# A change to a kernel

A Trainium2 kernel in raw Bass. Each change is traced through the code before it is run; then its result is given, and at the end why.

## The inputs

From the reference program:

~~~python
D_MODEL = 1024
BATCH = 1
SEQ = 512
DEPTH = 2
N_META = 16
EXPAND = 2
D_INNER = EXPAND * D_MODEL
N_A = DEPTH // 2
N_B = DEPTH - N_A
GLA_HEADS = 4
GLA_DK_TOTAL = D_INNER // 2
GLA_HEAD_K = GLA_DK_TOTAL // GLA_HEADS
GLA_HEAD_V = D_INNER // GLA_HEADS
GLA_GATE_RANK = 16
GLA_GATE_NORMALIZER = 16.0
GLA_CHUNK = 16
GLA_IN_COLS = 2 * GLA_DK_TOTAL + D_INNER + GLA_GATE_RANK + D_INNER
FOX_HEADS = 16
FOX_HEAD_DIM = D_INNER // FOX_HEADS
FOX_BLOCK = 128
FOX_IN_COLS = 2 * D_INNER
KV_COLS = 2 * D_INNER + FOX_HEADS
RMS_EPS = 1e-6
NEG_INF = -1e30
kernel_name = "gla_fox_yoco_meta_hybrid"
_drawn_inputs = setup_inputs
def setup_inputs(seed: int = 0) -> dict:
    key = jax.random.key(seed)
    ks = jax.random.split(key, 16)
    f32 = jnp.float32
    nrm = lambda k, shape, scale: jax.random.normal(k, shape, f32) * scale
    return {
        "x": nrm(ks[0], (BATCH, SEQ, D_MODEL), 1.0),
        "meta_tokens": nrm(ks[1], (N_META, D_MODEL), 1.0),
        "norm_g": 1.0 + nrm(ks[2], (DEPTH, D_MODEL), 0.02),
        "gla_w_in": nrm(ks[3], (N_A, D_MODEL, GLA_IN_COLS), D_MODEL ** -0.5),
        "gla_w_gate_up": nrm(ks[4], (N_A, GLA_GATE_RANK, GLA_DK_TOTAL), GLA_GATE_RANK ** -0.5),
        "gla_b_gate": nrm(ks[5], (N_A, GLA_DK_TOTAL), 0.02),
        "gla_head_norm_g": 1.0 + nrm(ks[6], (N_A, GLA_HEAD_V), 0.02),
        "gla_w_out": nrm(ks[7], (N_A, D_INNER, D_MODEL), 0.5 * D_INNER ** -0.5),
        "kv_norm_g": 1.0 + nrm(ks[8], (D_MODEL,), 0.02),
        "fox_w_kv": nrm(ks[9], (D_MODEL, KV_COLS), D_MODEL ** -0.5),
        "fox_b_forget": nrm(ks[10], (FOX_HEADS,), 0.02),
        "fox_w_in": nrm(ks[11], (N_B, D_MODEL, FOX_IN_COLS), D_MODEL ** -0.5),
        "fox_w_out": nrm(ks[12], (N_B, D_INNER, D_MODEL), 0.5 * D_INNER ** -0.5),
        "final_norm_g": 1.0 + nrm(ks[13], (D_MODEL,), 0.02),
    }
def setup_inputs(seed=0):
    import zlib
    import numpy as np
    out = dict(_drawn_inputs(seed))
    spreads = {}
    factors = {'norm_g': 4.274,
     'gla_b_gate': 8.0,
     'gla_head_norm_g': 8.0,
     'kv_norm_g': 8.0,
     'fox_b_forget': 8.0,
     'final_norm_g': 2.746}
    for name, (base, spread) in spreads.items():
        noise = np.random.default_rng([zlib.crc32(name.encode()), seed]).standard_normal(out[name].shape)
        drawn = base * np.exp(spread * noise) if base else spread * noise
        out[name] = __import__('jax').numpy.asarray(drawn.astype(out[name].dtype))
    for name, factor in factors.items():
        out[name] = (out[name] * factor).astype(out[name].dtype)
    return out
~~~

## The kernel

This version passes the check below. Parts that the changes do not touch are left out, as marked.

~~~python
import concourse.bass as bass
from concourse import mybir
from contextlib import ExitStack
F32 = mybir.dt.float32
F32R = mybir.dt.float32r
I32 = mybir.dt.int32
ALU = mybir.AluOpType
ACT = mybir.ActivationFunctionType
AX = mybir.AxisListType
P = 128
D_MODEL = 1024
D_INNER = 2 * D_MODEL
META = 16
SEQ = 512
T = META + SEQ
HALF = T // 2
KT = D_MODEL // P
# ... lines 18 to 20 left out
CH = 1024
GLA_HEADS = 4
GLA_DK, GLA_DV = D_INNER // 2 // GLA_HEADS, D_INNER // GLA_HEADS
CT, VT = GLA_DK // P, GLA_DV // P
# ... lines 25 to 29 left out
YT = D_INNER // P
EPS = 1e-6
LO_RING, HI_RING = 6, 4
# ... lines 33 to 37 left out
G_NORM0, G_KV, G_NORM1, G_FIN, B_GATE, G_HEAD, B_F, V_ALL = 0, 8, 16, 24, 32, 40, 44, 45
# ... lines 39 to 56 left out
EXPS = ["qd", "kd", "q32", "k32", "q64", "k64", "kb", "qb", "eb", "qm", "km"]
# ... lines 58 to 66 left out
R_HI, R_MID, R_LO, R_ALL = 0, 32, 64, 64 + META
ROOT_AT, CUM_AT = 272, 432
FIRST_STRIPS = ["Q00", "Q01", "K00", "K01", "V00", "R00", "V01", "R01"]
GP = [("w", 0), ("s", 0)] + [(x, h) for h in range(1, GLA_HEADS) for x in "qkvrws"]
GP_STRIPS = {"q": ("Q", 0, 1), "k": ("K", 0, 1), "v": ("V", 1, 0), "r": ("R", 1, 0), "w": ("V", 3, 2), "s": ("R", 3, 2)}
GP_BANK = {1: 2, 6: 2, 7: 2, 2: 3, 5: 0, 3: 0, 4: 1}
GP_ORDER = []
for _n in range(len(GP)):
# ... lines 75 to 81 stand in the diff
def gp_out_at(n, name):
    return len(GP_OUT) * n + (GP_OUT_W if GP[n][0] == "w" else GP_OUT).index(name) + 1
def pair_chunks(n):
    return [f"p{n:02d}{x}" for x in "aeb"]
def gla_jobs(h):
    first = ["Q00", "Q01", "K00", "G00", "G01", "K01", "V00", "R00", "X00", "V01", "R01"] if h == 0 else [f"A{h - 1}3", f"X{h}0"]
# ... lines 88 to 128 left out
    elif _job[0] in "XG" or _job in ("K00", "LOWF"):
# ... lines 130 to 146 left out
CHUNKS = (FIRST_STRIPS + [c for n in range(len(GP)) for c in pair_chunks(n)] + [f"W{d}{half}" for d in range(KT) for half in "ab"]
          + ["k0", "u00", "u01", "u02", "u03", "k1", "q0"] + [x for h in range(FOX_HEADS) for x in fox_chunks(h)]
          + [f"w{d}{half}" for d in range(3) for half in "ab"] + [f"s{p}{i}" for p in range(len(PAIRS)) for i in range(7)]
# ... lines 150 to 156 stand in the diff
PRODUCTS = (1, 5, 2, 6, 7, 4, 3)
def made(h, product):
    return len(GP_ORDER) + len(PRODUCTS) * (h - S0) + PRODUCTS.index(product) + 1
OUTPUTS = ("11", "n5", "m", "22", "21", "12")
def output(h, name):
    return len(GP_OUT) * len(GP) + len(OUTPUTS) * (h - S0) + OUTPUTS.index(name) + 1
# ... lines 163 to 172 left out
def two(ap):
    return ap.rearrange("p (h n) -> p h n", h=2)
def program(nc, xT, consts, vecs, w_low, w_up, w_all, w_f, out, rows_out):
    with ExitStack() as c:
        def sb(name, shape, dt=F32, on=c):
            return on.enter_context(nc.sbuf_tensor(name, shape, dt))
        def sem(name):
            return c.enter_context(nc.semaphore(name))
        psum = c.enter_context(nc.psum_tensor("psum", [P, 8 * BANK], F32))
        cst = sb("cst", [P, C_ALL])
        vec = sb("vec", [P, V_ALL])
        eps_all = sb("eps", [P, NBLK + 3])
        eps, eps_q = eps_all[:, 0:1], eps_all[:, NBLK + 2:NBLK + 3]
        with ExitStack() as one:
            hT = sb("hT", [P, KT, T], F32, one)
        with ExitStack() as one:
            tl = sb("tl", [P, KT, T], F32R, one)
# ... lines 190 to 192 left out
        with ExitStack() as one:
            y = sb("y", [P, YT, T], F32, one)
            raw = sb("raw", [P, LO_RING, CH], F32, one)
        y_lo = sb("y_lo", [P, YT, T], F32R)
        w_lo = sb("w_lo", [P, LO_RING, CH], F32R)
        w_hi = sb("w_hi", [P, HI_RING, CH], F32R)
# ... lines 199 to 202 left out
        acc = sb("acc", [P, T])
        with ExitStack() as one:
            rstd = sb("rstd", [P, T], F32, one)
        rstd_lo = sb("rstd_lo", [P, T], F32R)
        rtok = sb("rtok", [P, NBLK + 1])
        f_raw = sb("f_raw", [P, KT, RANK])
# ... lines 209 to 215 stand in the diff
                x_raw = sb("x_raw", [P, KT, T], F32, two_)
            xl = sb("xl", [P, KT, T], F32R, one)
            q = sb("q", [P, CT, T], F32, one)
            k_ = sb("k", [P, CT, T], F32, one)
            b_ = sb("b", [P, CT, T], F32, one)
            s1 = sb("s1", [P, CT, T], F32, one)
            s2 = sb("s2", [P, CT, T], F32, one)
            qj = sb("qj", [P, CT, QJ_ALL], F32, one)
            kb = sb("kb", [P, CT, SEQ], F32, one)
            qd = sb("qd", [P, CT, SEQ], F32, one)
# ... lines 226 to 290 left out
        def part_of(x, k, t):
            return x[:, k * KT // 2:(k + 1) * KT // 2, t * HALF:(t + 1) * HALF]
        sums_raw = [y[:, 4 + 2 * n:6 + 2 * n, :].rearrange("p a n -> p (a n)").rearrange("p (k n) -> p k n", n=HALF) for n in range(4)]
        GP_X = {1: (part_of(xh, 0, 0), part_of(xl, 0, 0)), 2: (part_of(xh, 1, 0), part_of(xl, 1, 0)), 3: (part_of(xh, 1, 1), part_of(xl, 1, 1)),
                5: (th[:, 0], part_of(tl, 0, 0)), 6: (th[:, 1], part_of(tl, 0, 1)), 7: (th[:, 2], part_of(tl, 1, 0)),
# ... lines 296 to 309 stand in the diff
        def pair_to(n):
            x, h = GP[n]
# ... lines 312 to 345 left out
        def bank(b, c0=0, c1=BANK, p0=0, p1=P):
            return psum[p0:p1, b * BANK + c0:b * BANK + c1]
        def halves(b, rows=P):
            return psum[0:rows, b * BANK:(b + 2) * BANK].rearrange("p (h n) -> p h n", h=2)[:, :, 0:HALF]
        def slot(job):
            return PLACE[job]
# ... lines 352 to 368 left out
        w_loaded = [sem(f"w_loaded{n}") for n in range(LO_RING)]
        ones_loaded = sem("ones_loaded")
        first_loaded, first_hi, half_lo = (sem(n) for n in ("first_loaded", "first_hi", "half_lo"))
        vec_loaded, low_loaded, cst_loaded, up_loaded, f_loaded, stored = (
            sem(n) for n in ("vec_loaded", "low_loaded", "cst_loaded", "up_loaded", "f_loaded", "stored"))
        hi_made, lo_made = sem("hi_made"), sem("lo_made")
        job_done, half_done, sums_done, score_done, rtok_done, prob_done = (
            sem(n) for n in ("job_done", "half_done", "sums_done", "score_done", "rtok_done", "prob_done"))
        xh_made, xl_made, squared, added, rooted, rstd_made, rtok_made = (
            sem(n) for n in ("xh_made", "xl_made", "squared", "added", "rooted", "rstd_made", "rtok_made"))
        low_made, zeroed, stack_zeroed, g_stack_zeroed, glow_copied, glow_summed, glow_hi, glow_lo, up_hi, up_lo, up_stacked = (
# ... lines 380 to 389 stand in the diff
            sem(n) for n in ("h_made", "zh_made", "zl_made", "x2g_made", "x2_normed", "x2h_made", "x2l_made"))
        t_made, thi_made, tlo_made, sum_made, s1hi_made, s1lo_made, prod_done = (
            sem(n) for n in ("t_made", "thi_made", "tlo_made", "sum_made", "s1hi_made", "s1lo_made", "prod_done"))
        copied, out_made, y_kept, y_back = (sem(n) for n in ("copied", "out_made", "y_kept", "y_back"))
        sq_made, acc_made = sem("sq_made"), sem("acc_made")
# ... lines 395 to 454 left out
        def wait_chunk_used(eng, n):
            name = CHUNKS[n]
            if name[0] == "p":
                eng.wait_ge(prod_done, GP_AT[({"a": 2, "e": 3, "b": 4}[name[3]], int(name[1:3]))])
            elif name[0] == "u":
                g, part = int(name[1]), int(name[2])
                if part < VH - 1:
                    eng.wait_ge(u_used, (VH - 1) * g + part + 1)
                else:
                    eng.wait_ge(job_done, JOB[f"u{g}"] + 1)
            elif name[0] in "rqe" and strassen(int(name[1:])):
                eng.wait_ge(prod_done, made(int(name[1:]), {"r": 2, "e": 3, "q": 4}[name[0]]))
            elif name[0] == "s":
                eng.wait_ge(prod_done, tail_made(int(name[1]), ("n1", "n", "m1", "m", "5", "6", "3")[int(name[2])]))
            elif name[0] not in "Ww":
                eng.wait_ge(job_done, JOB[name] + 1)
            elif name[2] == "b":
                eng.wait_ge(job_done, JOB[name[0:2]] + 1)
            else:
                eng.wait_ge(half_done, int(name[1]) + 1 if name[0] == "W" else KT + 1 + min(int(name[1]), 3))
        def done(eng, job):
            eng.wait_ge(job_done, JOB[job] + 1)
        block = c.enter_context(nc.Block())
        @block.sync
        def _(sp):
            def load(n):
                if n >= LO_RING:
                    wait_chunk_used(sp, n - LO_RING)
                sp.dma_start(raw[:, n % LO_RING, :], w_all[AT[CHUNKS[n]]]).then_inc(w_loaded[n % LO_RING], 16)
# ... lines 484 to 493 left out
            load(3)
            sp.dma_start(f_raw[:], w_f).then_inc(f_loaded, 16)
            sp.wait_ge(up_hi, 1)
            sp.wait_ge(g_stack_zeroed, 1)
            for r in (R_HI, R_MID):
# ... lines 499 to 504 stand in the diff
                else:
                    sp.wait_ge(g_cum, CT * GLA_HEADS + 1)
                    sp.dma_start(sums, fb).then_inc(sums_kept, 16)
                    sp.wait_ge(sums_kept, 16)
# ... lines 509 to 518 left out
            for n in range(4, len(CHUNKS)):
# ... lines 520 to 537 left out
                if n == back:
                    sp.wait_ge(prod_done, made(NS - 1, PRODUCTS[-1]))
                    sp.wait_ge(y_kept, 16 * (NS - 1))
                    for h in range(NS - 1):
                        sp.dma_start(y[:, h, 0:SEQ], y_keep[h]).then_inc(y_kept if h < YT // 2 else y_back, 16)
                if n == CHUNK[f"r{FOX_HEADS - 1}"] + LO_RING:
                    done(sp, f"r{FOX_HEADS - 1}")
# ... lines 545 to 551 stand in the diff
                sp.dma_start(out[:, d:d + 2, :], hT[:, d:d + 2, META:META + HS]).then_inc(stored, 16)
            for b in range(2):
                sp.wait_ge(row_dve, b + 1)
                sp.dma_start(rows_out[b * BLK:(b + 1) * BLK, BANK:2 * BANK], t_rows[b][1]).then_inc(stored, 16)
            sp.wait_ge(stored, 16 * (KT // 2 + 2))
            sp.wait_ge(stored_act, 16 * 2)
        @block.gpsimd
        def _(pool):
# ... lines 560 to 566 left out
            def first_weight_sums():
# ... lines 568 to 570 left out
                s2, s4 = raw[:, e % LO_RING, 0:CH // 2], raw[:, e % LO_RING, CH // 2:CH]
# ... lines 572 to 580 left out
            def later_weight_sums(h):
# ... lines 582 to 584 left out
                s2, s4 = raw[:, e % LO_RING, 0:CH // 2], raw[:, e % LO_RING, CH // 2:CH]
                pool.wait_ge(sum_made, 4 * i + 2)
                wait_chunk_used(pool, e - LO_RING)
                nc.gpsimd.tensor_tensor(s2, s1_raw[:], w11, ALU.add).then_inc(sum_made, 1)
                pool.wait_ge(sum_made, 4 * i + 3)
# ... lines 590 to 674 stand in the diff
                if h + 1 < FOX_HEADS:
# ... lines 676 to 679 left out
        def _(act):
            def split(n):
# ... lines 682 to 684 left out
                if name[0] == "s" and name[2] in "456":
                    i = int(name[2]) - 4
                    act.wait_ge(sum_made, tail_sum(int(name[1]), (1, 3, 4)[i]))
                    wait_chunk_used(act, n - HI_RING)
                    nc.scalar.activation(w_hi[:, n % HI_RING, 0:SW], s_raw[:, i], ACT.Copy).then_inc(hi_made, 1)
                    return
# ... lines 691 to 700 stand in the diff
                    act.wait_ge(w_loaded[n % LO_RING], 16 * LOADS[n])
                    if name[0] == "q" and strassen(int(name[1:])):
                        act.wait_ge(sum_made, 4 * (int(name[1:]) - S0) + 2)
                if n >= HI_RING:
                    wait_chunk_used(act, n - HI_RING)
# ... lines 706 to 760 left out
            for r in (R_HI, R_LO):
                nc.scalar.activation(g_stack[r:r + RANK, :], glow, ACT.Copy).then_inc(glow_hi, 1)
            def gate_abs(h, t):
                done(act, f"G{h}{t}")
# ... lines 765 to 777 stand in the diff
                done(act, f"V{h}{v}")
                if 4 * h + v >= 2:
                    done(act, f"X{h}{v - 2}" if v >= 2 else f"X{h - 1}{v + 2}")
                nc.scalar.activation(two(gvt2[v % 2]), halves(slot(f"V{h}{v}")), ACT.Copy).then_inc(vt_made, 1)
# ... lines 782 to 875 left out
            def y_high(h):
                act.wait_ge(score_done, GLA_HEADS)
                for i in range(4 * h, 4 * h + 4):
                    act.wait_ge(yn_made, i + 1)
                    nc.scalar.activation(y_hi[:, i, :], y[:, i, :], ACT.Copy).then_inc(yhi_made, 1)
            def keep(n, i):
# ... lines 882 to 907 stand in the diff
# ... lines 908 to 916 left out
# ... lines 917 to 927 stand in the diff
# ... lines 928 to 931 left out
                    token_sums_high(3)
# ... lines 933 to 1303 left out
        def _(dve):
            def split(n):
                if n >= len(CHUNKS):
                    return
# ... lines 1308 to 1314 stand in the diff
                        wait_chunk_used(dve, n - LO_RING)
                        nc.vector.tensor_tensor(w_lo[:, n % LO_RING, 0:SW], s_raw[:, i - 4], w_hi[:, n % HI_RING, 0:SW].bitcast(F32), ALU.subtract).then_inc(lo_made, 1)
# ... lines 1317 to 1329 left out
            def tt(out, a, b, op, made):
                nc.vector.tensor_tensor(out, a, b, op).then_inc(made, 1)
# ... lines 1332 to 1383 left out
            dve.wait_ge(rstd_made, 1)
# ... lines 1385 to 1397 stand in the diff
                dve.wait_ge(g_log, h + 1)
                nc.vector.tensor_tensor_scan(b_[:, t, :], reset, s2[:, t, :], 0.0, ALU.mult, ALU.add).then_inc(g_cum, 1)
# ... lines 1400 to 1403 left out
            def exped(h, name):
# ... lines 1405 to 1426 left out
            def mul_qd(h):
                queries_made(h)
                exped(h, "qd")
                tt(qd[:], qd[:], q[:, :, 0:SEQ], ALU.mult, whole_made)
# ... lines 1431 to 1456 left out
            def muls_far(h):
                keys_made(h)
                tt(kb[:], kb[:], k_[:, :, 0:SEQ], ALU.mult, whole_made)
# ... lines 1460 to 1502 left out
            def gla_scores_lo(h):
                if h:
                    done(dve, f"A{h - 1}3")
                for n, (src, c0, c1, rows) in enumerate(((bank(4, 0, 400), 0, 400, P), (bank(5, 0, 400), 400, 800, P),
# ... lines 1507 to 1509 left out
                    lo = g_lo[:, c0:c1] if rows == P else g_hi[R_MID:R_MID + META, c0:c1]
# ... lines 1511 to 1537 left out
            def y_low(h):
                for i in range(4 * h, 4 * h + 4):
                    dve.wait_ge(yhi_made, i + 1)
                    tt(y_lo[:, i, :], y[:, i, :], y_hi[:, i, :].bitcast(F32), ALU.subtract, ylo_made)
            def first_low(n):
                if n == len(GP):
# ... lines 1544 to 1565 stand in the diff
                    done(dve, f"X{h - 1}{3 if name[0] == '1' else 2}")
                elif x == "w":
                    done(dve, f"X{h}{1 if name[0] == '1' else 0}")
                elif x == "r":
                    dve.wait_ge(y_made, 4 * h - (0 if name[0] == "1" else 1))
                elif x == "s":
# ... lines 1572 to 1586 stand in the diff
                    dve.wait_ge(glow_hi, 1)
                    dve.wait_ge(glow_summed, 4)
                    tt(g_stack[R_MID:R_MID + RANK, :], glow, g_stack[R_HI:R_HI + RANK, :].bitcast(F32), ALU.subtract, glow_lo)
# ... lines 1590 to 1602 left out
                    gate_sum(0, 1)
# ... lines 1604 to 1631 stand in the diff
                    pair_out(n - 1, "12")
# ... lines 1633 to 1635 left out
                    pair_out(n, "11")
# ... lines 1637 to 1642 stand in the diff
                    pair_low(n + 1, "a")
                    pair_low(n + 1, "e")
                    n = pair("k", h)
                    pair_out(n - 1, "12")
# ... lines 1647 to 1654 stand in the diff
                    pair_low(n + 1, "e")
                    difs_last(h)
                    n = pair("v", h)
                    pair_out(n - 1, "12")
                    pair_low(n, "b")
# ... lines 1660 to 1665 stand in the diff
                    pair_low(n + 1, "e")
                    mul_qj(h)
                    half_inverse(h - 1, 0)
                    n = pair("r", h)
                    pair_out(n - 1, "12")
                    pair_low(n, "b")
                    pair_out(n, "11")
# ... lines 1673 to 1680 stand in the diff
                    pair_low(n + 1, "e")
                n = pair("w", h)
                if h:
                    gla_mask(h)
# ... lines 1685 to 1698 stand in the diff
                    y_low(0)
                n = pair("s", h)
# ... lines 1701 to 1704 left out
                    y_low(1)
# ... lines 1706 to 1711 stand in the diff
                pair_out(n, "11")
                pair_low(n, "b")
                first_low(n + 1)
                if h + 1 < GLA_HEADS:
# ... lines 1716 to 1721 stand in the diff
                pair_low(n + 1, "a")
            split(CHUNK["W0b"])
            pair_out(len(GP) - 1, "12")
# ... lines 1725 to 2222 left out
        def _(pe):
# ... lines 2224 to 2387 left out
            def gla_transposed(h, v):
                if h == 0 and v < 2:
                    pe.wait_ge(vt_made, v + 1)
                else:
                    pe.wait_ge(out_made, gp_out_at(pair("v" if v < 2 else "w", h), "12" if v % 2 else "21"))
                if h + 1 == GLA_HEADS and v == 1:
                    pe.wait_ge(glo_made, 5 * h + 5)
                transposed(f"X{h}{v}", gvt2[v % 2])
# ... lines 2396 to 2402 stand in the diff
                    pe.wait_ge(half_lo, n + 2)
# ... lines 2404 to 2417 stand in the diff
                    else:
                        pe.wait_ge(vt_made, 2)
                        pe.wait_ge(strip_made, 6)
                elif product == 6:
                    pe.wait_ge(copied, 3 * n + 1)
                elif product == 7:
                    pe.wait_ge(copied, 3 * n + 2)
                elif product == 3:
                    pe.wait_ge(out_made, gp_out_at(n, "22"))
                elif n:
                    pe.wait_ge(out_made, gp_out_at(n - 1, {2: "11", 5: "12", 4: "21"}[product]))
                x = GP_X[product]
# ... lines 2430 to 2436 stand in the diff
            for h in range(GLA_HEADS):
# ... lines 2438 to 2814 left out
def kernel(x, meta_tokens, norm_g, gla_w_in, gla_w_gate_up, gla_b_gate, gla_head_norm_g, gla_w_out, kv_norm_g,
# ... lines 2816 to 2832 left out
    for name in LOADED:
# ... lines 2834 to 2838 left out
        elif name[0] in "Ww":
            half_rows = name[-1] == "b"
            chunks.append(rows(wo1 if name[0] == "W" else wo2, CH * half_rows, KT, n * P, P))
        elif name[0] in "QKVRp":
# ... lines 2843 to 2849 stand in the diff
            chunks.append(strip(w1, base + (h * per_head + t) * P))
# ... lines 2851 to 2856 left out
    vec = np.zeros((P, V_ALL), np.float32)
# ... lines 2858 to 2873 left out
    ins = {
        "xT": tokens.T.reshape(KT, P, T).transpose(1, 0, 2),
        "consts": cst,
        "vecs": vec,
        "w_low": strip(w1, o_low, RANK).reshape(P, KT, RANK),
        "w_up_": arr(gla_w_gate_up)[0],
# ... lines 2880 to 2886 stand in the diff
    rows_out = nc.dram_tensor("rows_out", (HS, D_MODEL), F32, kind="ExternalOutput").ap()
# ... lines 2888 to 2891 left out
~~~

## The check

Each version is built for the chip and then run in the instruction-level simulator with its race detector on. The run must end, and the outputs must be finite and agree with the reference within bounds. A version can fail by a data race, a semaphore race, a deadlock, NaN or inf, wrong values, a read of memory that it has not written, or a refusal by the build. The simulator fills memory that was never written with NaN and refuses most reads of bytes that still belong to an earlier tile.

## Change 1, to the kernel above

~~~diff
--- before.py
+++ after.py
@@ -75,7 +75,7 @@
     GP_ORDER += [(1, _n)] + ([(3, _n - 1)] if _n else []) + [(p, _n) for p in (2, 6, 5, 7, 4)]
 GP_ORDER += [(3, len(GP) - 1)]
 GP_AT = {x: i + 1 for i, x in enumerate(GP_ORDER)}
-X_NORMED = 2 * KT
+T_AT = {0: 1, 2: 2, 1: 3, 3: 4}
 GP_OUT, GP_OUT_W = ("11", "22", "21", "12"), ("22", "21", "11", "12")
 def pair(x, h):
     return GP.index((x, h))
@@ -150,7 +150,7 @@
           + [f"w{KT - 1}{half}" for half in "ab"])
 CHUNK = {c: n for n, c in enumerate(CHUNKS)}
 def loaded(c):
-    return c[0] != "e" and not (c[0] == "s" and c[2] in "456") and not (c[0] == "p" and c[3] == "e")
+    return c[0] != "e" and not (c[0] == "s" and c[2] in "456")
 LOADED = [c for c in CHUNKS if loaded(c)]
 AT = {c: n for n, c in enumerate(LOADED)}
 LOADS = [sum(loaded(CHUNKS[m]) for m in range(n % LO_RING, n + 1, LO_RING)) for n in range(len(CHUNKS))]
@@ -209,7 +209,10 @@
         f_w = sb("f_w", [P, KT, RANK])
         zeros = sb("zeros", [P, P])
         th = sb("th", [P, 3, KT // 2, HALF], F32R)
-        u1, u2, u3 = (sb(f"u{n}", [P, HALF]) for n in (1, 2, 3))
+        u3 = sb("u3", [P, HALF])
+        with ExitStack() as one:
+            s1_odd = sb("s1_odd", [P, CH // 2], F32, one)
+        s1_odd_lo = sb("s1_odd_lo", [P, CH // 2], F32R)
         with ExitStack() as one:
             xh = sb("xh", [P, KT, T], F32R, one)
             with ExitStack() as two_:
@@ -296,14 +299,14 @@
                 4: (part_of(xh, 0, 1), part_of(tl, 1, 1))}
         def four(ap):
             return ap.rearrange("p (k n) -> p k n", n=P)
-        xs1 = slice(HALF, HALF + P), slice(HALF + P, HALF + 2 * P)
-        gs1_hi = xl[:, 0:KT // 2, xs1[1]]
+        gs1_hi = xl[:, 0:2, HALF:HALF + 2 * P]
+        u1, u2 = x_raw[:, 2, HALF:T], x_raw[:, 3, HALF:T]
         def gs1(n):
             if n == 0:
-                return four(y[:, 3, 0:CH // 2]), four(y_lo[:, 3, 0:CH // 2])
+                return y[:, 3, 0:CH // 2], y_lo[:, 3, 0:CH // 2]
             if n % 2:
-                return x_raw[:, 0:KT // 2, xs1[0]], xl[:, 0:KT // 2, xs1[0]]
-            return four(rstd[:, 0:CH // 2]), four(rstd_lo[:, 0:CH // 2])
+                return s1_odd[:], s1_odd_lo[:]
+            return rstd[:, 0:CH // 2], rstd_lo[:, 0:CH // 2]
         def pair_raw(n, x):
             c = raw[:, CHUNK[f"p{n:02d}{x}"] % LO_RING, :]
             return c[:, 0:CH // 2], c[:, CH // 2:CH]
@@ -380,10 +383,11 @@
             sem(n) for n in ("low_made", "zeroed", "stack_zeroed", "g_stack_zeroed", "glow_copied", "glow_summed", "glow_hi", "glow_lo", "up_hi", "up_lo", "up_stacked"))
         strip_made, vt_made, silu_made, vhi_made, vlo_made = (
             sem(n) for n in ("strip_made", "vt_made", "silu_made", "vhi_made", "vlo_made"))
-        gsum_made = sem("gsum_made")
-        xn_made, bhi_made, blo_made, pool_lo, whole_made = (sem(n) for n in ("xn_made", "bhi_made", "blo_made", "pool_lo", "whole_made"))
-        g_abs, g_exp, g_ln, g_min, g_log, g_cum, dif_made, exp_made, mul_made = (
-            sem(n) for n in ("g_abs", "g_exp", "g_ln", "g_min", "g_log", "g_cum", "dif_made", "exp_made", "mul_made"))
+        s1_loaded = [sem(f"s1_loaded{n}") for n in range(2)]
+        s1_sum, s3_sum, s2_sum = (sem(n) for n in ("s1_sum", "s3_sum", "s2_sum"))
+        xn_made, whole_made = (sem(n) for n in ("xn_made", "whole_made"))
+        g_act, g_min, g_log, g_cum, dif_made, exp_made, mul_made = (
+            sem(n) for n in ("g_act", "g_min", "g_log", "g_cum", "dif_made", "exp_made", "mul_made"))
         masked, ghi_made, glo_made, hsq_made, hacc_made, y_made, yn_made, yhi_made, ylo_made = (
             sem(n) for n in ("masked", "ghi_made", "glo_made", "hsq_made", "hacc_made", "y_made", "yn_made", "yhi_made", "ylo_made"))
         h_made, zh_made, zl_made, x2g_made, x2_normed, x2h_made, x2l_made = (
@@ -499,6 +503,22 @@
                 sp.dma_start(up_stack[r:r + RANK, :].bitcast(F32), up_h.bitcast(F32)).then_inc(up_stacked, 16)
             sp.wait_ge(up_lo, 1)
             sp.dma_start(up_stack[R_LO:R_LO + RANK, :].bitcast(F32), up_l.bitcast(F32)).then_inc(up_stacked, 16)
+            def load_pair(m):
+                n, x = int(CHUNKS[m][1:3]), CHUNKS[m][3]
+                if x == "a":
+                    load(m)
+                    if n == 1:
+                        done(sp, "R01")
+                    elif n == 2:
+                        sp.wait_ge(strip_made, 6)
+                        sp.wait_ge(xn_made, KT)
+                        sp.wait_ge(s1_sum, 16)
+                    elif n:
+                        sp.wait_ge(prod_done, GP_AT[(5, n - 2)])
+                    sp.dma_start(gs1(n)[0], w_all[AT[f"p{n:02d}b"], :, 0:CH // 2]).then_inc(s1_loaded[n % 2], 16)
+                elif x == "b":
+                    load(m)
+                    load(m - 1)
             def spread_sums(h):
                 if h:
                     sp.wait_ge(biased, NBLK * h)
@@ -545,7 +565,9 @@
                     sp.wait_ge(zhi_made, YT // 2 + 1)
                     for r in range(2 * QR):
                         sp.dma_start(yr[:, r, :], y_keep[r]).then_inc(y_back, 16)
-                if loaded(CHUNKS[n]):
+                if CHUNKS[n][0] == "p":
+                    load_pair(n)
+                elif loaded(CHUNKS[n]):
                     load(n)
             for d in range(0, KT, 2):
                 sp.wait_ge(final_made, d // 2 + 1)
@@ -590,85 +612,29 @@
                 nc.gpsimd.tensor_tensor(s4, s2, w12, ALU.add).then_inc(sum_made, 1)
             def ptt(out, a, b, op, made):
                 nc.gpsimd.tensor_tensor(out, a, b, op).then_inc(made, 1)
-            pool.wait_ge(vec_loaded, 16)
-            pool.wait_ge(xl_made, KT)
-            done(pool, "LOW")
-            for k in range(KT):
-                pool.wait_ge(squared, k + 1)
-                nc.gpsimd.tensor_scalar(hT[:, k, :], hT[:, k, :], vec[:, G_NORM0 + k:G_NORM0 + k + 1], 1.0, ALU.mult, ALU.mult).then_inc(xn_made, 1)
-            pool.wait_ge(rstd_made, 1)
-            for k in range(KT):
-                pool.wait_ge(xn_made, k + 1)
-                ptt(hT[:, k, :], hT[:, k, :], rstd[:], ALU.mult, xn_made)
-            b11, b12, b21, b22 = (part_of(hT, k, t) for k in range(2) for t in range(2))
-            pool.wait_ge(xn_made, X_NORMED)
-            pool.wait_ge(glow_hi, 2)
-            pool.wait_ge(glow_lo, 1)
-            pool.wait_ge(up_stacked, 16 * 3)
-            ptt(sums_raw[0], b12, b11, ALU.subtract, xn_made)
-            pool.wait_ge(xn_made, X_NORMED + 1)
-            ptt(sums_raw[1], b22, sums_raw[0], ALU.subtract, xn_made)
-            ptt(sums_raw[2], b22, b12, ALU.subtract, xn_made)
-            pool.wait_ge(xn_made, X_NORMED + 2)
-            ptt(sums_raw[3], sums_raw[1], b21, ALU.subtract, xn_made)
-            def pool_low(n):
-                if n == 0:
-                    pool.wait_ge(bhi_made, 1)
-                    ptt(part_of(tl, 0, 1), sums_raw[1], th[:, 1].bitcast(F32), ALU.subtract, pool_lo)
-                    return
-                pool.wait_ge(bhi_made, 6 + n - 1)
-                if n == 1:
-                    ptt(part_of(xl, 1, 1), b22, part_of(xh, 1, 1).bitcast(F32), ALU.subtract, pool_lo)
-                else:
-                    pool.wait_ge(pool_lo, 2)
-                    ptt(part_of(tl, 1, 1), sums_raw[3], part_of(xh, 0, 1).bitcast(F32), ALU.subtract, pool_lo)
             def pair_sums(n):
-                a11, a12 = (four(x) for x in pair_raw(n, "a"))
-                s3, a22 = (four(x) for x in pair_raw(n, "b"))
-                s2, s4 = (four(x) for x in pair_raw(n, "e"))
-                s1_, s1l = gs1(n)
-                for x in "ab":
-                    m = CHUNK[f"p{n:02d}{x}"]
-                    pool.wait_ge(w_loaded[m % LO_RING], 16 * LOADS[m])
-                if n == 1:
-                    done(pool, "R01")
-                elif n == 2:
-                    pool.wait_ge(strip_made, 6)
-                elif n > 2:
-                    pool.wait_ge(prod_done, GP_AT[(5, n - 2)])
-                ptt(s1_, s3, a22, ALU.add, gsum_made)
-                pool.wait_ge(gsum_made, 4 * n + 1)
-                ptt(s3, a11, s3, ALU.subtract, gsum_made)
-                wait_chunk_used(pool, CHUNK[f"p{n:02d}e"] - LO_RING)
-                pool.wait_ge(gsum_made, 4 * n + 2)
-                ptt(s2, a22, s3, ALU.subtract, gsum_made)
-                pool.wait_ge(gsum_made, 4 * n + 3)
-                ptt(s4, a12, s2, ALU.subtract, gsum_made)
-                if n == 0:
-                    pool_low(0)
-                pool.wait_ge(s1hi_made, n + 1)
-                ptt(s1l, s1_, gs1_hi.bitcast(F32), ALU.subtract, s1lo_made)
-            def head_rows(h):
-                pool.wait_ge(rstd_made, h + 2)
-                pool.wait_ge(y_made, 4 * h + 4)
-                for i in range(4 * h, 4 * h + 4):
-                    ptt(y[:, i, :], y[:, i, :], acc[:], ALU.mult, yn_made)
-            def whole_mul(h, to, by, x, exped):
-                pool.wait_ge(exp_made, h * len(EXPS) + EXPS.index(exped) + 1)
-                pool.wait_ge(out_made, gp_out_at(pair(x, h), "12"))
-                ptt(to, to, by[:, :, 0:SEQ], ALU.mult, whole_made)
+                a, e, b = (CHUNK[f"p{n:02d}{x}"] for x in "aeb")
+                from_a, from_b = (w_all[AT[f"p{n:02d}{x}"]] for x in "ab")
+                s1_ = gs1(n)[0]
+                s2 = raw[:, e % LO_RING, 0:CH // 2]
+                s4 = raw[:, e % LO_RING, CH // 2:CH]
+                s3 = raw[:, b % LO_RING, 0:CH // 2]
+                pool.wait_ge(s1_loaded[n % 2], 16 * (n // 2 + 1))
+                pool.dma_start(s1_, from_b[:, CH // 2:CH], accum_op=ALU.add).then_inc(s1_sum, 16)
+                pool.wait_ge(w_loaded[b % LO_RING], 16 * LOADS[b])
+                if n:
+                    pool.wait_ge(s3_sum, 16 * n)
+                pool.dma_start(s3, from_a[:, 0:CH // 2], accum_op=ALU.add).then_inc(s3_sum, 16)
+                pool.wait_ge(w_loaded[e % LO_RING], 16 * LOADS[e])
+                if n:
+                    pool.wait_ge(s2_sum, 48 * n)
+                pool.dma_start(s4, from_a[:, 0:CH // 2], accum_op=ALU.add).then_inc(s2_sum, 16)
+                pool.wait_ge(s1_sum, 16 * (n + 1))
+                pool.wait_ge(s2_sum, 48 * n + 16)
+                pool.dma_start(s2, s1_, accum_op=ALU.add).then_inc(s2_sum, 16)
+                pool.dma_start(s4, s1_, accum_op=ALU.add).then_inc(s2_sum, 16)
             for n in range(len(GP)):
-                x, h = GP[n]
-                if h and x == "r":
-                    whole_mul(h, qd[:], q, "q", "qd")
-                elif h and x == "w":
-                    whole_mul(h, kb[:], k_, "k", "kb")
                 pair_sums(n)
-                if n == 0:
-                    pool_low(1)
-                    pool_low(2)
-                if h and x == "s":
-                    head_rows(h - 1)
             mask_sums(0)
             first_weight_sums()
             for h in range(FOX_HEADS):
@@ -691,10 +657,11 @@
                 if name[0] == "s" and name[2] == "0":
                     act.wait_ge(sum_made, tail_sum(int(name[1]), 2))
                 if name[0] == "p":
-                    if name[3] == "a":
-                        act.wait_ge(w_loaded[n % LO_RING], 16 * LOADS[n])
-                    else:
-                        act.wait_ge(gsum_made, 4 * int(name[1:3]) + {"b": 2, "e": 4}[name[3]])
+                    act.wait_ge(w_loaded[n % LO_RING], 16 * LOADS[n])
+                    if name[3] == "b":
+                        act.wait_ge(s3_sum, 16 * (int(name[1:3]) + 1))
+                    elif name[3] == "e":
+                        act.wait_ge(s2_sum, 48 * (int(name[1:3]) + 1))
                 elif name[0] == "e":
                     act.wait_ge(sum_made, 4 * (int(name[1:]) - S0 + 1))
                 else:
@@ -765,13 +732,13 @@
                 if h:
                     act.wait_ge(mul_made, (h - 1) * len(MULS) + MULS.index("qj0") + 1)
                 col = B_GATE + h * CT + t
-                nc.scalar.activation(two(s1[:, t, :]), halves(slot(f"G{h}{t}")), ACT.Abs, bias=vec[:, col:col + 1]).then_inc(g_abs, 1)
+                nc.scalar.activation(two(s1[:, t, :]), halves(slot(f"G{h}{t}")), ACT.Abs, bias=vec[:, col:col + 1]).then_inc(g_act, 1)
             def gate_exp(h):
-                act.wait_ge(g_abs, 2 * h + 2)
-                nc.scalar.activation(s1[:], s1[:], ACT.Exp, scale=-1.0).then_inc(g_exp, 1)
+                act.wait_ge(g_act, 4 * h + 2)
+                nc.scalar.activation(s1[:], s1[:], ACT.Exp, scale=-1.0).then_inc(g_act, 1)
             def gate_log(h):
-                act.wait_ge(g_exp, h + 1)
-                nc.scalar.activation(s1[:], s1[:], ACT.Ln, bias=1.0).then_inc(g_ln, 1)
+                act.wait_ge(g_act, 4 * h + 3)
+                nc.scalar.activation(s1[:], s1[:], ACT.Ln, bias=1.0).then_inc(g_act, 1)
             def dif(h, name):
                 act.wait_ge(dif_made, h * len(DIFS) + DIFS.index(name) + 1)
             def gla_value(h, v):
@@ -882,26 +849,26 @@
                 act.wait_ge(prod_done, GP_AT[((1, 6, 7)[i], n)])
                 if n:
                     act.wait_ge(out_made, gp_out_at(n - 1, ("11", "12", "21")[i]))
-                nc.scalar.activation((u1, u2, u3)[i][:], bank(GP_BANK[1], 0, HALF), ACT.Copy).then_inc(copied, 1)
+                nc.scalar.activation((u1, u2, u3[:])[i], bank(GP_BANK[1], 0, HALF), ACT.Copy, scale=(1.0, 1.0, -1.0)[i]).then_inc(copied, 1)
             def s1_high(n):
                 if n == len(GP):
                     return
-                act.wait_ge(gsum_made, 4 * n + 1)
+                act.wait_ge(s1_sum, 16 * (n + 1))
                 if n:
                     act.wait_ge(prod_done, GP_AT[(5, n - 1)])
                 else:
                     done(act, "R01")
-                nc.scalar.activation(gs1_hi, gs1(n)[0], ACT.Copy).then_inc(s1hi_made, 1)
+                nc.scalar.activation(gs1_hi, two(gs1(n)[0]), ACT.Copy).then_inc(s1hi_made, 1)
             def pair_high(n, x):
                 split(CHUNK[f"p{n:02d}{x}"] if n < len(GP) else CHUNK["W0a" if x == "a" else "W0b"])
             def token_sums_high(n):
-                act.wait_ge(xn_made, X_NORMED + n + 1)
+                act.wait_ge(xn_made, KT + T_AT[n])
                 if n == 3:
-                    nc.scalar.activation(part_of(xh, 0, 1), sums_raw[3], ACT.Copy).then_inc(bhi_made, 1)
-                else:
-                    nc.scalar.activation(th[:, n], sums_raw[n], ACT.Copy).then_inc(bhi_made, 1)
+                    nc.scalar.activation(part_of(xh, 0, 1), sums_raw[3], ACT.Copy).then_inc(xh_made, 1)
+                else:
+                    nc.scalar.activation(th[:, n], sums_raw[n], ACT.Copy).then_inc(xh_made, 1)
             def tokens_high(k, t):
-                nc.scalar.activation(part_of(xh, k, t), part_of(hT, k, t), ACT.Copy).then_inc(bhi_made, 1)
+                nc.scalar.activation(part_of(xh, k, t), part_of(hT, k, t), ACT.Copy).then_inc(xh_made, 1)
             for h in range(GLA_HEADS):
                 if h == 0:
                     ahead("Q01")
@@ -917,11 +884,11 @@
                     gla_values_hi(0, 0)
                     gla_value(0, 1)
                     split(CHUNK["p00a"])
-                    token_sums_high(1)
                     token_sums_high(0)
                     token_sums_high(2)
+                    token_sums_high(1)
                     gla_gate(0, 0)
-                    act.wait_ge(xn_made, X_NORMED)
+                    act.wait_ge(xn_made, KT)
                     done(act, "R01")
                     tokens_high(0, 0)
                     tokens_high(1, 0)
@@ -1308,7 +1275,7 @@
                 name = CHUNKS[n]
                 dve.wait_ge(hi_made, n + 1)
                 if name[0] == "p":
-                    dve.wait_ge(gsum_made, 4 * int(name[1:3]) + {"b": 3, "e": 4}[name[3]])
+                    dve.wait_ge(*((s3_sum, 16 * (int(name[1:3]) + 1)) if name[3] == "b" else (s2_sum, 48 * (int(name[1:3]) + 1))))
                 if name[0] == "s":
                     p, i = int(name[1]), int(name[2])
                     if i > 3:
@@ -1385,13 +1352,13 @@
             dve.wait_ge(glow_summed, 3)
             tt(glow, glow, rstd[0:RANK, :], ALU.mult, glow_summed)
             def gate_min(h, t):
-                dve.wait_ge(g_abs, 2 * h + t + 1)
+                dve.wait_ge(g_act, 4 * h + t + 1)
                 if h:
                     dve.wait_ge(exp_made, h * len(EXPS))
                 col = B_GATE + h * CT + t
                 nc.vector.tensor_scalar(two(s2[:, t, :]), halves(slot(f"G{h}{t}")), vec[:, col:col + 1], 0.0, ALU.add, ALU.min).then_inc(g_min, 1)
             def gate_logs(h):
-                dve.wait_ge(g_ln, h + 1)
+                dve.wait_ge(g_act, 4 * h + 4)
                 dve.wait_ge(g_min, 2 * h + 2)
                 tt(s2[:], s2[:], s1[:], ALU.subtract, g_log)
             def gate_sum(h, t):
@@ -1544,22 +1511,27 @@
                     split(CHUNK["W0a"])
                     return
                 dve.wait_ge(hi_made, CHUNK[f"p{n:02d}a"] + 1)
-                dve.wait_ge(gsum_made, 4 * n + 2)
                 m = CHUNK[f"p{n:02d}a"]
                 tt(w_lo[:, m % LO_RING, 0:CH // 2], raw[:, m % LO_RING, 0:CH // 2], w_hi[:, m % HI_RING, 0:CH // 2].bitcast(F32), ALU.subtract, half_lo)
+            def s1_low(n):
+                if n == len(GP):
+                    return
+                dve.wait_ge(s1hi_made, n + 1)
+                dve.wait_ge(s2_sum, 48 * (n + 1))
+                raw_, low = gs1(n)
+                tt(two(low), two(raw_), gs1_hi.bitcast(F32), ALU.subtract, s1lo_made)
             def pair_low(n, x):
                 if n == len(GP):
                     return
                 if x != "a":
                     split(CHUNK[f"p{n:02d}{x}"])
                     return
-                dve.wait_ge(gsum_made, 4 * n + 4)
                 m = CHUNK[f"p{n:02d}a"]
                 tt(w_lo[:, m % LO_RING, CH // 2:CH], raw[:, m % LO_RING, CH // 2:CH], w_hi[:, m % HI_RING, CH // 2:CH].bitcast(F32), ALU.subtract, lo_made)
             def pair_out(n, name):
                 x, h = GP[n]
                 a, b = pair_to(n)
-                product, u, i = {"11": (2, u1, 0), "22": (5, u3, 2), "21": (4, u3, 2), "12": (3, u2, 1)}[name]
+                product, u, i = {"11": (2, u1, 0), "22": (5, u3[:], 2), "21": (4, u3[:], 2), "12": (3, u2, 1)}[name]
                 dve.wait_ge(copied, 3 * n + i + 1)
                 dve.wait_ge(prod_done, GP_AT[(product, n)])
                 if x == "v":
@@ -1572,15 +1544,40 @@
                     dve.wait_ge(y_made, 4 * h + (2 if name[0] == "1" else 1))
                 c = (int(name[1]) - 1) * HALF
                 to = (a if name[0] == "1" else b)[:, c:c + HALF]
-                tt(to, u[:], bank(GP_BANK[product], 0, HALF), ALU.subtract if name == "21" else ALU.add, out_made)
+                tt(to, u, bank(GP_BANK[product], 0, HALF), ALU.subtract if name == "22" else ALU.add, out_made)
             def tokens_low(k, t, n):
-                dve.wait_ge(bhi_made, n)
-                tt(part_of(xl, k, t), part_of(hT, k, t), part_of(xh, k, t).bitcast(F32), ALU.subtract, blo_made)
+                dve.wait_ge(xh_made, KT + n)
+                tt(part_of(xl, k, t), part_of(hT, k, t), part_of(xh, k, t).bitcast(F32), ALU.subtract, xl_made)
             def token_sums_low(c, k, t, hi, n, used):
-                dve.wait_ge(bhi_made, n)
-                dve.wait_ge(blo_made, used)
-                dve.wait_ge(xn_made, X_NORMED + 4)
-                tt(part_of(tl, k, t), sums_raw[c], hi.bitcast(F32), ALU.subtract, blo_made)
+                dve.wait_ge(xh_made, KT + n)
+                if used:
+                    dve.wait_ge(xl_made, KT + used)
+                dve.wait_ge(xn_made, KT + 4)
+                tt(part_of(tl, k, t), sums_raw[c], hi.bitcast(F32), ALU.subtract, xl_made)
+            def norm_tokens(k):
+                dve.wait_ge(xl_made, k + 1)
+                dve.wait_ge(squared, k + 1)
+                nc.vector.scalar_tensor_tensor(hT[:, k, :], hT[:, k, :], vec[:, G_NORM0 + k:G_NORM0 + k + 1], rstd[:], op0=ALU.mult, op1=ALU.mult).then_inc(xn_made, 1)
+            def token_sum(c):
+                b11, b12, b21, b22 = (part_of(hT, k, t) for k in range(2) for t in range(2))
+                if c == 0:
+                    dve.wait_ge(xn_made, KT)
+                    dve.wait_ge(glow_lo, 1)
+                    dve.wait_ge(up_stacked, 16 * 3)
+                    tt(sums_raw[0], b11, b12, ALU.subtract, xn_made)
+                elif c == 2:
+                    tt(sums_raw[2], b22, b12, ALU.subtract, xn_made)
+                elif c == 1:
+                    dve.wait_ge(xn_made, KT + 2)
+                    nc.vector.scalar_tensor_tensor(sums_raw[1], sums_raw[2], -1.0, b11, op0=ALU.mult, op1=ALU.subtract).then_inc(xn_made, 1)
+                else:
+                    dve.wait_ge(xn_made, KT + 3)
+                    tt(sums_raw[3], sums_raw[1], b21, ALU.add, xn_made)
+            def head_row(h, i):
+                dve.wait_ge(rstd_made, h + 2)
+                dve.wait_ge(y_made, 4 * h + 4)
+                i += 4 * h
+                tt(y[:, i, :], y[:, i, :], acc[:], ALU.mult, yn_made)
             for h in range(GLA_HEADS):
                 if h == 0:
                     gla_query(0, 0)
@@ -1604,28 +1601,38 @@
                     difs_first(0)
                     difs_second(0)
                     ahead("V00")
+                    done(dve, "LOW")
+                    dve.wait_ge(rstd_made, 1)
+                    for k in range(KT // 2):
+                        norm_tokens(k)
                     difs_third(0)
                     difs_last(0)
+                    for k in range(KT // 2, KT):
+                        norm_tokens(k)
                     gla_gate(0, 0)
                     mul_qd(0)
                     mul_q32(0)
                     mul_q64(0)
                     mul_qj(0)
                     mul_qc(0)
+                    for i in (0, 2, 1, 3):
+                        token_sum(i)
                     muls_far(0)
                     gla_values_lo(0, 0)
                     muls_k(0)
                     gla_gate(0, 1)
-                    dve.wait_ge(xn_made, X_NORMED)
+                    token_sums_low(1, 0, 1, th[:, 1], 3, 0)
                     done(dve, "R01")
                     tokens_low(0, 0, 4)
                     first_low(0)
                     tokens_low(1, 0, 5)
                     pair_low(0, "a")
-                    token_sums_low(0, 0, 0, th[:, 0], 2, 1)
+                    token_sums_low(0, 0, 0, th[:, 0], 1, 2)
+                    s1_low(0)
                     pair_low(0, "e")
+                    token_sums_low(2, 1, 0, th[:, 2], 2, 3)
                     gla_mask(0)
-                    token_sums_low(2, 1, 0, th[:, 2], 3, 2)
+                    tokens_low(1, 1, 6)
                 else:
                     n = pair("q", h)
                     pair_low(n, "e")
@@ -1637,6 +1644,7 @@
                     first_low(n + 1)
                     gla_out(h - 1, 3)
                     head_add(h - 1, 3)
+                    s1_low(n + 1)
                     pair_out(n, "22")
                     pair_out(n, "21")
                     head_sum_lo(h - 1)
@@ -1647,8 +1655,10 @@
                     pair_low(n, "b")
                     pair_out(n, "11")
                     difs_third(h)
+                    mul_qd(h)
                     mul_q32(h)
                     first_low(n + 1)
+                    s1_low(n + 1)
                     pair_out(n, "22")
                     pair_out(n, "21")
                     pair_low(n + 1, "a")
@@ -1660,6 +1670,7 @@
                     pair_out(n, "11")
                     mul_q64(h)
                     first_low(n + 1)
+                    s1_low(n + 1)
                     pair_out(n, "22")
                     pair_out(n, "21")
                     pair_low(n + 1, "a")
@@ -1673,8 +1684,10 @@
                     half_inverse(h - 1, 1)
                     mul_qc(h)
                     gla_values_lo(h, 0)
+                    muls_far(h)
                     muls_k(h)
                     first_low(n + 1)
+                    s1_low(n + 1)
                     pair_out(n, "22")
                     pair_out(n, "21")
                     pair_low(n + 1, "a")
@@ -1685,14 +1698,20 @@
                     pair_out(n - 1, "12")
                 gla_scores_lo(h)
                 pair_low(n, "b")
+                if h == 0:
+                    token_sums_low(3, 1, 1, part_of(xh, 0, 1), 7, 6)
                 if h + 1 < GLA_HEADS:
                     gate_min(h + 1, 0)
                 first_low(n + 1)
+                s1_low(n + 1)
                 pair_out(n, "22")
                 if h + 1 < GLA_HEADS:
                     gate_min(h + 1, 1)
                 pair_out(n, "21")
                 pair_out(n, "11")
+                if h:
+                    head_row(h - 1, 0)
+                    head_row(h - 1, 1)
                 pair_low(n + 1, "a")
                 pair_low(n + 1, "e")
                 if h + 1 == GLA_HEADS:
@@ -1706,6 +1725,9 @@
                 else:
                     gate_logs(h + 1)
                     gate_sum(h + 1, 0)
+                if h:
+                    head_row(h - 1, 2)
+                    head_row(h - 1, 3)
                 gla_out(h, 1)
                 gla_values_lo(h, 2)
                 head_add(h, 1)
@@ -1716,6 +1738,7 @@
                     gate_sum(h + 1, 1)
                     difs_first(h + 1)
                     difs_second(h + 1)
+                s1_low(n + 1)
                 pair_out(n, "22")
                 pair_out(n, "21")
                 gla_values_lo(h, 3)
@@ -2396,7 +2419,8 @@
             def pair_weights(n, product):
                 if product == 5:
                     pe.wait_ge(s1lo_made, n + 1)
-                    return gs1_hi, gs1(n)[1]
+                    low = gs1(n)[1]
+                    return [(gs1_hi[:, k // 2, k % 2 * P:(k % 2 + 1) * P], low[:, k * P:(k + 1) * P]) for k in range(KT // 2)]
                 x, half = {1: ("a", 0), 2: ("a", 1), 6: ("e", 0), 3: ("e", 1), 7: ("b", 0), 4: ("b", 1)}[product]
                 m = CHUNK[f"p{n:02d}{x}"]
                 if product == 1:
@@ -2404,14 +2428,14 @@
                 else:
                     pe.wait_ge(lo_made, m + 1)
                 c = slice(half * CH // 2, (half + 1) * CH // 2)
-                return four(w_hi[:, m % HI_RING, c]), four(w_lo[:, m % LO_RING, c])
+                hi, low = four(w_hi[:, m % HI_RING, c]), four(w_lo[:, m % LO_RING, c])
+                return [(hi[:, k, :], low[:, k, :]) for k in range(KT // 2)]
             def gp(product, n):
                 w = pair_weights(n, product)
                 if n == 0:
-                    hi, sem_lo, lo = {1: (4, blo_made, 1), 2: (5, blo_made, 2), 6: (1, pool_lo, 1), 5: (2, blo_made, 3),
-                                      7: (3, blo_made, 4), 4: (7, pool_lo, 3), 3: (6, pool_lo, 2)}[product]
-                    pe.wait_ge(bhi_made, hi)
-                    pe.wait_ge(sem_lo, lo)
+                    hi, lo = {1: (4, 2), 2: (5, 3), 6: (3, 1), 5: (1, 4), 7: (2, 5), 3: (6, 6), 4: (7, 7)}[product]
+                    pe.wait_ge(xh_made, KT + hi)
+                    pe.wait_ge(xl_made, KT + lo)
                 if product == 1:
                     if n:
                         pe.wait_ge(copied, 3 * n)
@@ -2430,7 +2454,7 @@
                 o = bank(GP_BANK[product], 0, HALF)
                 for k in range(KT // 2):
                     for a, b in PARTS:
-                        i = nc.tensor.matmul(o, w[a][:, k, :], x[b][:, k, :], start=product not in (3, 6, 7) and k == a == b == 0,
+                        i = nc.tensor.matmul(o, w[k][a], x[b][:, k, :], start=product not in (3, 6, 7) and k == a == b == 0,
                                              stop=k == KT // 2 - 1 and a == 1,
                                              skip_group_check=product in (3, 6, 7))
                 i.then_inc(prod_done, 1)
@@ -2843,7 +2867,7 @@
             if name[0] == "p":
                 of, h = GP[int(name[1:3])]
                 kind, *both = GP_STRIPS[of]
-                t = both["ab".index(name[3])]
+                t = both[name[3] == "b"]
             else:
                 kind, h, t = name[0], int(name[1]), int(name[2])
             base, per_head = {"Q": (0, CT), "K": (o_k, CT), "V": (o_v, VT), "R": (o_r, VT)}[kind]
@@ -2880,7 +2904,7 @@
         "w_all": np.stack(chunks),
         "w_f": strip(wkv, 2 * D_INNER, FOX_HEADS).reshape(P, KT, RANK),
     }
-    nc = bacc.Bacc("TRN2", target_bir_lowering=False, num_devices=1, dynamic_dma_scratch_size=256)
+    nc = bacc.Bacc("TRN2", target_bir_lowering=False, num_devices=1, dynamic_dma_scratch_size=1024)
     ins = {k: np.ascontiguousarray(v) for k, v in ins.items()}
     aps = [nc.dram_tensor(k, v.shape, F32, kind="ExternalInput").ap() for k, v in ins.items()]
     out = nc.dram_tensor("outT", (P, KT, HS), F32, kind="ExternalOutput").ap()
~~~

### Trace

1. Hunks in diff order.
   - `T_AT` replaces `X_NORMED`.
   - `loaded` now admits `p..e`, which shifts `LOADED`, `AT` and `LOADS`.
   - SBUF: `u1`, `u2` move into `x_raw`; `s1_odd`/`s1_odd_lo` are new, stacked on one address.
   - `gs1_hi` is reshaped to `[P,2,256]`; `gs1` returns flat 512 columns.
   - Semaphores: `s1_loaded[2]`, `s1_sum`, `s3_sum`, `s2_sum`, `g_act` arrive; `gsum_made`, `bhi_made`, `blo_made`, `pool_lo`, `g_abs`, `g_exp`, `g_ln` go.
   - SP gains `load_pair`. Pool's arithmetic becomes accumulating DMAs.
   - ACT: waits, the `u3` scale, and token order 0,2,1.
   - DVE takes `norm_tokens`, `token_sum`, the low parts, `s1_low`, `head_row`, and `mul_qd`/`muls_far` for h>0.
   - PE: per-k weight lists and new waits.
   - Host: `e` holds strip a; DMA scratch grows from 256 to 1024.

2. Do the add-only sums still give the product? New weights: N1=a21+a22, N3=a11+a21, N2=a11+N1, N4=a12+a11+N1. This is the old scheme with the second weight row negated: S1=-N1, S2=-N2, S3=N3, S4=N4. Tokens: `b11 - b12` is -T1; sums 2 is unchanged; `sums_raw[2]*-1 - b11` is -T2; `sums_raw[1] + b21` is -T4. Thus P5=N1(-T1), P6=N2(-T2) and P7 keep their negated-row signs, and P4=a22(-T4). Bank 2 gives U1, U2, U3, and `scale` makes `u3` = -U3. "21" is -U3+P4 and "22" is -U3-P5, the true second row. "12" reads bank 0 (P5+P3) plus U2. The signs agree.

3. Do the chunks carry those bytes? `both[name[3] == "b"]` gives a and e strip `both[0]`, b strip `both[1]`. Slot e starts as (a11,a12); its second half adds a11 and then s1, its first half adds s1. Slot b's first half a21 adds a11. They match N4, N2, N3; products 6, 3, 7, 4 read those halves.

4. Are the accumulates ordered? The Trainium skill's DMA page says nothing holds the bytes between an accumulate's read and write. For n=0: s1 waits `s1_loaded[0]`≥16; s3 waits `w_loaded[b]`; s4's first add waits `w_loaded[e]` and raises `s2_sum` to 16. The adds of s1 wait `s1_sum`≥16 and `s2_sum`≥16, touch different halves, and bring it to 48. For n=1, `s2_sum`≥48 is required before another increment; the end is 96. For n=19 the end is 960. Consumers wait only for full 48(n+1). SWDGE and DRAM-source accumulation are legal on Pool. No partial total is used.

5. Can the s1 buffer be overwritten early? `s1_odd_lo` lies over `s1_odd`, and `s1_low` writes in place. It waits `s1hi_made` and `s2_sum`≥48(n+1), so ACT and both DMA readers are finished. Reload at n>2 waits product (5,n-2), behind `s1lo_made`. n=2 waits `strip_made` 6 and `xn_made` 8 for `rstd`, and `s1_sum` 16, which also keeps `s1_loaded[0]` past its first wait. For n=0 no wait precedes the write of `y[:,3]` beyond chunk K00's use; whether an early alias occupies that row is in the omitted lines.

6. Does loading b before e jam SP? Indices for n=0: a=8, e=9, b=10, waiting K00, K01, V00. For middle n, a waits (2,n-2), b waits (4,n-2), e waits (3,n-2). `GP_ORDER` puts (3,n-2) after (1,n-1), later than (4,n-2), so the swapped order follows PE. Different ring slots preserve each `w_loaded` count.

7. Does `s1_low(n+1)` before `pair_out(n,"22")` form a cycle? It needs (5,n) through `s1_high`, and e's load needs (3,n-1), whose "22" output for n-1 was made earlier. Neither needs the blocked output. ACT's later call positions are omitted; the visible dependencies have no cycle.

8. Token region and aliases. `tl` follows the closed `hT` stack. `xl_made` beyond 8: sums1=1, b11=2, b21=3, sums0=4, sums2=5, b22=6, sums3=7. `tl(0,1)` replaces b12 after all sums (`xn_made` 12). The others wait `used` 2, 3, 6, so each hT quarter was read. PE's low table {1:2,2:3,6:1,5:4,7:5,3:6,4:7} agrees. ACT highs are 0→1, 2→2, 1→3, then b11→4, b21→5; 6 and 7 fit b22 and the printed `token_sums_high(3)`.

9. Does ACT wait on DVE while DVE waits on ACT at startup? ACT's `token_sums_high(0)` precedes ACT `gla_gate(0,0)`, while DVE's own `gla_gate(0,0)` precedes `token_sum`. `strip_made` 6 gating R00/R01 banks and `rstd` suggests DVE makes the strip and ACT follows, but both bodies are omitted. The printed lines show no reverse wait.

10. The `xl` quarter (0,1): `gs1_hi` takes rows 0-1, columns 264-519; `u1`, `u2` take rows 2, 3, columns 264-527. They are disjoint, and no `GP_X` entry reads `part_of(xl,0,1)`. `s1_high(0)` waits R01; `keep(0,0)` waits product (1,0). Later copies wait DVE's previous output. PE slices k=0..3 at row k//2 and column (k%2)*128 match `two()`.

11. Removed Pool waits. `glow_hi`≥2 is dropped and `glow_lo` kept; DVE has already waited for gate exponentials that follow those ACT copies, and the skill's PSUM page gives ScalarE strict FIFO. `g_act` per head is abs 1-2, exp 3, log 4: first values 1-4, last 13-16, matching all waits. `first_low` loses its Pool wait because a11 is now taken from DRAM.

12. Moved multiplies and rows. `mul_qd(h)` then `muls_far(h)` keep two `whole_made` increments in order; `mul_q32` beside it already needs a later exponential. `head_row(h-1)` needs `y_made` 4h, already required by the r outputs, and all four precede `head_add(h,1)`. The body of `head_add` is in omitted lines, and its own waits cannot be decided.

13. Space: two 1056-byte tiles leave and one 2048-byte tile enters, with a small scratch increase; the total cannot be formed.

14. Forecast: signs, counts and reuse agree. The riskiest new access is in-place `s1_low` beside the accumulating DMAs, closed by `dve.wait_ge(s2_sum, 48 * (n + 1))`. Remaining risk is the early `y[:,3]` write and omitted ACT order; a pass is expected.

Verdict before the run: it passes the check (chance of passing: 78 in 100).

### Result

The version passed the check.

## Why change 1 passed

A near version failed with a semaphore race:

~~~text
SemaphoreRace: SP (I-99) increments semaphore 155:s1_loaded0 from 16 to 32 and is not ordered after Pool (I-625)'s wait for it >= 16, which can be met by SP (I-82) (incremented it to 16) and also by this update: on hardware the wait may pass after either.
~~~

From that version to this one:

~~~diff
--- before.py
+++ after.py
@@ -513,4 +513,5 @@
                         sp.wait_ge(strip_made, 6)
                         sp.wait_ge(xn_made, KT)
+                        sp.wait_ge(s1_sum, 16)
                     elif n:
                         sp.wait_ge(prod_done, GP_AT[(5, n - 2)])
~~~

`s1_loaded[0]` serves every even pair. The n=0 load brings it to 16, for which Pool waits with `pool.wait_ge(s1_loaded[n % 2], 16 * (n // 2 + 1))`; the n=2 load brings it to 32. In the near version the n=2 load's own waits were `strip_made` and `xn_made`, and the `load(m)` ahead of it waited for product (2, 0), whose operands do not come from Pool's sums; none of these shows that Pool had passed that wait or that the n=0 load had landed. The message names exactly this: SP (I-99), 16 to 32, against Pool (I-625)'s wait for 16, which SP (I-82) can also meet.

The one differing line, `sp.wait_ge(s1_sum, 16)`, closes it. Pool issues the accumulate that raises `s1_sum` after its wait, and the full 16 means that accumulate has landed. Later reloads are held by `GP_AT[(5, n - 2)]`, since product 5 follows `s1lo_made`, `s1_high` and so `s1_sum`.

The rule behind the message: an increment that an earlier wait did not count but that could meet it must be ordered after that wait or after the increments the wait counted. The Trainium skill's DMA page supports it for the chip: engines finish independently, so two DMAs in flight on one semaphore can fill a count before the first has landed. Here that would let the accumulate start on unfinished bytes; not run on a chip.

The trace in hindsight. The forecast was right. Step 5 decided it: "`s1_sum` 16, which also keeps `s1_loaded[0]` past its first wait" is the line that separates the two versions, although step 14 ranked the in-place `s1_low` as riskier. Step 5 is false in "no wait precedes the write of `y[:,3]` beyond chunk K00's use": SP's queue has earlier passed printed waits on `up_hi`, `g_stack_zeroed` and `up_lo`, and loads 6 and 7 wait for chunks 0 and 1. The signs, the 960 end count and the `xl_made` table recount correctly. Steps 9, 11 and 12 rested partly on omitted lines; the pass settles the startup order, `y[:,3]` reuse and `head_row` doubts for the simulator only.

To carry over. When a DMA load that feeds another engine alternates between two semaphores, check for each reuse, the first included, that the next increment is issued only after something the earlier waiter did past its wait, or after the loads that wait counted have landed. Waits that merely free the destination buffer need not show that.
